# Splitting the final expert-weighted sum (phase 7) between VectorE and TensorE, with the block-0 final norm moved inside it

A Trainium2 kernel in raw Bass, reviewed for correctness before it was run.

## The reference

~~~python
import jax, jax.numpy as jnp
from jax import lax
import numpy as np
D_MODEL = 2048
BATCH = 1
SEQ = 256
DEPTH = 2
EPS = 1e-5
ROPE_THETA = 500000.0
BLOCK = 128
NEG_INF = -1e30
SWA_WINDOW = 128
A_Q_HEADS = 16
A_KV_HEADS = 4
A_HEAD_DIM = 64
A_Q_COLS = A_Q_HEADS * A_HEAD_DIM
A_KV_COLS = A_KV_HEADS * A_HEAD_DIM
B_WIDTH = 1024
CONV_WIDTH = 3
IN0_SPLITS = [A_Q_COLS, A_Q_COLS + A_KV_COLS, A_Q_COLS + 2 * A_KV_COLS,
              A_Q_COLS + 2 * A_KV_COLS + B_WIDTH, A_Q_COLS + 2 * A_KV_COLS + 2 * B_WIDTH]
IN0_COLS = A_Q_COLS + 2 * A_KV_COLS + 3 * B_WIDTH
MIX0_WIDTH = A_Q_COLS + B_WIDTH
C_Q_RANK = 512
C_HEADS = 16
C_HEAD_DIM = 128
IDX_HEADS = 16
IDX_HEAD_DIM = 64
INDEX_TOPK = 256
IN1_SPLITS = [C_Q_RANK, C_Q_RANK + C_HEAD_DIM, C_Q_RANK + 2 * C_HEAD_DIM,
              C_Q_RANK + 2 * C_HEAD_DIM + IDX_HEAD_DIM]
IN1_COLS = C_Q_RANK + 2 * C_HEAD_DIM + IDX_HEAD_DIM + IDX_HEADS
UQ_COLS = C_HEADS * C_HEAD_DIM + IDX_HEADS * IDX_HEAD_DIM
MIX1_WIDTH = C_HEADS * C_HEAD_DIM
PEER_HEADS = 8
PEER_N_KEYS = 128
PEER_EXPERTS = PEER_N_KEYS * PEER_N_KEYS
PEER_TOPK = 16
PEER_QDIM = 256
PEER_HALF = PEER_QDIM // 2
kernel_name = 'hybrid_swa_conv_dsa_peer'
def rms_norm(x, g):
    xf = x.astype(jnp.float32)
    y = xf * lax.rsqrt(jnp.mean(xf * xf, axis=-1, keepdims=True) + EPS)
    return (y * g.astype(jnp.float32)).astype(x.dtype)
def partial_rope(x, positions):
    dh = x.shape[-1]
    rot = dh // 4
    half = rot // 2
    inv = ROPE_THETA ** (-jnp.arange(half, dtype=jnp.float32) * 2.0 / rot)
    ang = positions.astype(jnp.float32)[:, :, None, None] * inv
    cos, sin = jnp.cos(ang), jnp.sin(ang)
    xf = x.astype(jnp.float32)
    x1, x2, rest = xf[..., :half], xf[..., half:rot], xf[..., rot:]
    out = jnp.concatenate([x1 * cos - x2 * sin, x2 * cos + x1 * sin, rest], axis=-1)
    return out.astype(x.dtype)
def sliding_window_gqa(q, k, v, sinks):
    Bn, S, Hq, dh = q.shape
    Hkv = k.shape[2]
    G = Hq // Hkv
    nb = S // BLOCK
    qb = q.reshape(Bn, nb, BLOCK, Hkv, G, dh)
    def band(t):
        tb = jnp.pad(t, ((0, 0), (BLOCK, 0), (0, 0), (0, 0))).reshape(Bn, nb + 1, BLOCK, Hkv, dh)
        return jnp.concatenate([tb[:, :-1], tb[:, 1:]], axis=2)
    kb, vb = band(k), band(v)
    s = jnp.einsum('bnqhgd,bnkhd->bnhgqk', qb, kb).astype(jnp.float32) * (dh ** -0.5)
    qi = jnp.arange(BLOCK)[:, None]
    kj = jnp.arange(2 * BLOCK)[None, :]
    diff = qi + BLOCK - kj
    in_win = (diff >= 0) & (diff < SWA_WINDOW)
    kpos = jnp.arange(nb)[:, None, None] * BLOCK - BLOCK + kj[None]
    valid = in_win[None] & (kpos >= 0)
    s = jnp.where(valid[None, :, None, None], s, NEG_INF)
    sink = jnp.broadcast_to(
        sinks.astype(jnp.float32).reshape(Hkv, G)[None, None, :, :, None, None],
        s.shape[:-1] + (1,))
    p = jax.nn.softmax(jnp.concatenate([s, sink], axis=-1), axis=-1)[..., :-1]
    o = jnp.einsum('bnhgqk,bnkhd->bnqhgd', p.astype(v.dtype), vb)
    return o.reshape(Bn, S, Hq * dh)
def short_gated_conv(b_gate, c_gate, h, conv_w):
    z = c_gate * h
    W = z.shape[-1]
    y = lax.conv_general_dilated(
        z, conv_w[:, None, :].astype(z.dtype), window_strides=(1,),
        padding=((CONV_WIDTH - 1, 0),), dimension_numbers=('NWC', 'WIO', 'NWC'),
        feature_group_count=W)
    return b_gate * y
def even_mixer(x, positions, norm_g, w_in, sinks, conv_w, w_out):
    Bn, S, _ = x.shape
    h = rms_norm(x, norm_g)
    q, k, v, bg, cg, hx = jnp.split(h @ w_in, IN0_SPLITS, axis=-1)
    q = partial_rope(q.reshape(Bn, S, A_Q_HEADS, A_HEAD_DIM), positions)
    k = partial_rope(k.reshape(Bn, S, A_KV_HEADS, A_HEAD_DIM), positions)
    v = v.reshape(Bn, S, A_KV_HEADS, A_HEAD_DIM)
    a_out = sliding_window_gqa(q, k, v, sinks)
    b_out = short_gated_conv(bg, cg, hx, conv_w)
    return x + jnp.concatenate([a_out, b_out], axis=-1) @ w_out
def indexed_sparse_attention(q, k, v, iq, ik, iw):
    Bn, S, H, dh = q.shape
    nb = S // BLOCK
    k_sel = min(INDEX_TOPK, S // 4)
    key_pos = jnp.arange(S)
    def blockify(t):
        return jnp.moveaxis(t.reshape((Bn, nb, BLOCK) + t.shape[2:]), 1, 0)
    def one_block(args):
        qb, iqb, iwb, qpos = args
        logits = jnp.einsum('bqhd,bsd->bqhs', iqb, ik).astype(jnp.float32)
        score = jnp.einsum('bqh,bqhs->bqs', iwb.astype(jnp.float32), jax.nn.relu(logits))
        causal = key_pos[None, :] <= qpos[:, None]
        score = jnp.where(causal[None], score, NEG_INF)
        _, idx = lax.top_k(score, k_sel)
        kg = jax.vmap(lambda kk, ii: kk[ii])(k, idx)
        vg = jax.vmap(lambda vv, ii: vv[ii])(v, idx)
        sel_valid = idx <= qpos[None, :, None]
        s = jnp.einsum('bqhd,bqkd->bqhk', qb, kg).astype(jnp.float32) * (dh ** -0.5)
        s = jnp.where(sel_valid[:, :, None, :], s, NEG_INF)
        p = jax.nn.softmax(s, axis=-1)
        return jnp.einsum('bqhk,bqkd->bqhd', p.astype(vg.dtype), vg)
    qpos_all = jnp.arange(S).reshape(nb, BLOCK)
    out = lax.map(one_block, (blockify(q), blockify(iq), blockify(iw), qpos_all))
    return jnp.moveaxis(out, 0, 1).reshape(Bn, S, H * dh)
def odd_mixer(x, positions, norm_g, w_in, g_qa, w_uq, w_out):
    Bn, S, _ = x.shape
    h = rms_norm(x, norm_g)
    cq, k, v, ik, iw = jnp.split(h @ w_in, IN1_SPLITS, axis=-1)
    uq = rms_norm(cq, g_qa) @ w_uq
    q, iq = jnp.split(uq, [C_HEADS * C_HEAD_DIM], axis=-1)
    q = partial_rope(q.reshape(Bn, S, C_HEADS, C_HEAD_DIM), positions)
    k = partial_rope(k.reshape(Bn, S, 1, C_HEAD_DIM), positions)[:, :, 0]
    iq = partial_rope(iq.reshape(Bn, S, IDX_HEADS, IDX_HEAD_DIM), positions)
    ik = partial_rope(ik.reshape(Bn, S, 1, IDX_HEAD_DIM), positions)[:, :, 0]
    iw = iw * ((IDX_HEADS ** -0.5) * (IDX_HEAD_DIM ** -0.5))
    o = indexed_sparse_attention(q, k, v, iq, ik, iw)
    return x + o @ w_out
def peer_ffn(h, w_q, sub_keys, u, v):
    Bn, S, D = h.shape
    nb = (Bn * S) // BLOCK
    hb = h.reshape(nb, BLOCK, D)
    def one_block(xb):
        q = (xb @ w_q).reshape(BLOCK, PEER_HEADS, 2, PEER_HALF)
        s = jnp.einsum('thcd,hcnd->thcn', q, sub_keys).astype(jnp.float32)
        top_s, top_i = lax.top_k(s, PEER_TOPK)
        cand_s = top_s[:, :, 0, :, None] + top_s[:, :, 1, None, :]
        cand_i = top_i[:, :, 0, :, None] * PEER_N_KEYS + top_i[:, :, 1, None, :]
        best_s, best_j = lax.top_k(cand_s.reshape(BLOCK, PEER_HEADS, -1), PEER_TOPK)
        eidx = jnp.take_along_axis(cand_i.reshape(BLOCK, PEER_HEADS, -1), best_j, axis=-1)
        g = jax.nn.softmax(best_s, axis=-1)
        ue = u[eidx]
        ve = v[eidx]
        act = jax.nn.gelu(jnp.einsum('thkd,td->thk', ue, xb).astype(jnp.float32), approximate=False)
        return jnp.einsum('thk,thkd->td', (g * act).astype(ve.dtype), ve)
    return lax.map(one_block, hb).reshape(Bn, S, D)
def setup_inputs(seed: int = 0) -> dict:
    key = jax.random.key(seed)
    ks = jax.random.split(key, 24)
    f32 = jnp.float32
    def nrm(k, shape, scale):
        return jax.random.normal(k, shape, f32) * scale
    def gain(k, n):
        return 1.0 + 0.02 * jax.random.normal(k, (n,), f32)
    return {
        'x': jax.random.normal(ks[0], (BATCH, SEQ, D_MODEL), f32),
        'positions': jnp.broadcast_to(jnp.arange(SEQ, dtype=jnp.int32), (BATCH, SEQ)),
        'norm_mix0': gain(ks[1], D_MODEL),
        'w_in0': nrm(ks[2], (D_MODEL, IN0_COLS), D_MODEL ** -0.5),
        'sinks0': nrm(ks[3], (A_Q_HEADS,), 0.5),
        'conv_w0': nrm(ks[4], (CONV_WIDTH, B_WIDTH), CONV_WIDTH ** -0.5),
        'w_out0': nrm(ks[5], (MIX0_WIDTH, D_MODEL), MIX0_WIDTH ** -0.5),
        'norm_ffn0': gain(ks[6], D_MODEL),
        'peer_wq0': nrm(ks[7], (D_MODEL, PEER_HEADS * PEER_QDIM), D_MODEL ** -0.5),
        'peer_keys0': nrm(ks[8], (PEER_HEADS, 2, PEER_N_KEYS, PEER_HALF), PEER_HALF ** -0.5),
        'peer_u0': nrm(ks[9], (PEER_EXPERTS, D_MODEL), D_MODEL ** -0.5),
        'peer_v0': nrm(ks[10], (PEER_EXPERTS, D_MODEL), 0.25),
        'norm_mix1': gain(ks[11], D_MODEL),
        'w_in1': nrm(ks[12], (D_MODEL, IN1_COLS), D_MODEL ** -0.5),
        'g_qa1': gain(ks[13], C_Q_RANK),
        'w_uq1': nrm(ks[14], (C_Q_RANK, UQ_COLS), C_Q_RANK ** -0.5),
        'w_out1': nrm(ks[15], (MIX1_WIDTH, D_MODEL), MIX1_WIDTH ** -0.5),
        'norm_ffn1': gain(ks[16], D_MODEL),
        'peer_wq1': nrm(ks[17], (D_MODEL, PEER_HEADS * PEER_QDIM), D_MODEL ** -0.5),
        'peer_keys1': nrm(ks[18], (PEER_HEADS, 2, PEER_N_KEYS, PEER_HALF), PEER_HALF ** -0.5),
        'peer_u1': nrm(ks[19], (PEER_EXPERTS, D_MODEL), D_MODEL ** -0.5),
        'peer_v1': nrm(ks[20], (PEER_EXPERTS, D_MODEL), 0.25),
        'norm_final': gain(ks[21], D_MODEL),
    }
def reference(x, positions,
              norm_mix0, w_in0, sinks0, conv_w0, w_out0,
              norm_ffn0, peer_wq0, peer_keys0, peer_u0, peer_v0,
              norm_mix1, w_in1, g_qa1, w_uq1, w_out1,
              norm_ffn1, peer_wq1, peer_keys1, peer_u1, peer_v1,
              norm_final):
    mixer_params = [(norm_mix0, w_in0, sinks0, conv_w0, w_out0),
                    (norm_mix1, w_in1, g_qa1, w_uq1, w_out1)]
    ffn_params = [(norm_ffn0, peer_wq0, peer_keys0, peer_u0, peer_v0),
                  (norm_ffn1, peer_wq1, peer_keys1, peer_u1, peer_v1)]
    for layer in range(DEPTH):
        if layer % 2 == 0:
            x = even_mixer(x, positions, *mixer_params[layer])
        else:
            x = odd_mixer(x, positions, *mixer_params[layer])
        g_ffn, wq, keys, u, v = ffn_params[layer]
        x = x + peer_ffn(rms_norm(x, g_ffn), wq, keys, u, v)
    return rms_norm(x, norm_final)
_drawn_inputs = setup_inputs
def setup_inputs(seed=0):
    import zlib
    import numpy as np
    out = dict(_drawn_inputs(seed))
    spreads = {}
    factors = {'sinks0': 3.546, 'g_qa1': 2.877, 'norm_ffn1': 3.737, 'norm_final': 2.76}
    for name, (base, spread) in spreads.items():
        noise = np.random.default_rng([zlib.crc32(name.encode()), seed]).standard_normal(out[name].shape)
        drawn = base * np.exp(spread * noise) if base else spread * noise
        out[name] = __import__('jax').numpy.asarray(drawn.astype(out[name].dtype))
    for name, factor in factors.items():
        out[name] = (out[name] * factor).astype(out[name].dtype)
    return out
~~~

## The kernel before

This version passed the check below.

Parts that the change does not touch are left out, as marked.

~~~python
from contextlib import ExitStack
import numpy as np
import concourse.bass as bass
from concourse import mybir
P = 128
D = 2048
T = 256
NB = T // P
KT_ = D // P
CH = 512
EPS = 1e-5
NEG = -1e30
TAKEN = -3e38
ROPE_THETA = 500000.0
HALF_ROT = 16
CONV_COLS = 1024
Q_RANK = 512
IN1_COLS = 848
TOPK_KEYS = 64
HEADS = 16
PEER_H = 8
PEER_K = 16
NKEY = 128
SLOTS = PEER_H * PEER_K
RING = 8
WSLOTS = 4
TRANSPOSES = [("h0", 0, 8), ("qk0", 0, 6), ("x1", 0, 3), ("keys0", 0, 4), ("x1", 1, 1), ("h1", 1, 4), ("q0", 1, 4)] + [
    (name, b, n) for b in (0, 1) for name, n in (("h2", 4), ("cq", 1), ("qk1", 7), ("keys1", 4 * (1 - b)), ("h3", 4), ("q1", 4))]
LARGE = [("in0_qkv", 0, 6, 3, 3, 0), ("in0_conv", 0, 12, 0, 0, 0), ("out0", 0, 8, 4, 0, 4)]
SMALL = [("wq0", 0, 16, 5, 5, 0), ("out0", 1, 16, 1, 0, 1), ("wq0", 1, 16, 1, 4, 0)] + [
    (name, b, *row) for b in (0, 1)
    for name, *row in (("in1", 8, 1, 2, 0), ("uq", 6, 2, 6, 0), ("out1", 16, 1, 0, 1), ("wq1", 16, 1, 4, 0))]
CONV_ORDER = (2, 3, 4, 5, 0, 1)
HALVES = 2 * len(CONV_ORDER)
CONV_BESIDE = [(2, 3), (4, 5), (6,), (7,), (8,), (9,), (10,), (11,)]
NORMS = [(0, (0, 1)), (1, (0,)), (1, (1,)), (2, (0,)), (3, (0,)), (2, (1,)), (3, (1,)),
         (4, (0,)), (4, (1,))]
SHARED = {1: 4, 3: 24, 5: 24}
DVE_COLS = 1024
XBANKS = (1, 2, 3)
DIAGS = 8
HEAD_OF_PLACE = [(0, 2, 1, 3), (0, 1, 2, 3)]
def ahead(table, name, b):
    return table[:[row[:2] for row in table].index((name, b))]
def tr_before(name, b=0):
    return sum(row[2] for row in ahead(TRANSPOSES, name, b))
def tiles_before(name, b=0):
    return sum(row[2] for row in ahead(LARGE if (name, b) in [r[:2] for r in LARGE] else SMALL, name, b))
def chunk_before(name, b=0):
    return sum(row[3] for row in ahead(LARGE + SMALL, name, b))
def copied_before(name, b=0):
    return sum(row[4] for row in ahead(LARGE + SMALL, name, b))
def added_before(name, b=0):
# ... lines 54 to 56 left out
def gains_loaded(n):
    return 1 + sum(NORMS[i][0] != NORMS[i - 1][0] for i in range(1, n + 1))
def shared_before(phase, n=0):
    return sum(SLOTS - j for p, j in SHARED.items() if p < phase) + (max(n - SHARED[phase], 0) if phase in SHARED else 0)
def norm_before(n):
    return sum(len(blocks) for _, blocks in NORMS[:n])
def program(nc, x, positions, norm_mix0, w_in0, sinks0, conv_w0, w_out0, norm_ffn0, peer_wq0,
# ... lines 64 to 69 left out
    ALU = mybir.AluOpType
    ACT = mybir.ActivationFunctionType
    AX = mybir.AxisListType
    ctx = ExitStack()
    with ctx:
        def sb(name, shape, dt=fp32):
            return ctx.enter_context(nc.sbuf_tensor(name, shape, dt))
        def sem(name):
            return ctx.enter_context(nc.semaphore(name))
        X = sb("X", [P, NB, D])
        H = sb("H", [P, NB, D])
        HT = sb("HT", [P, KT_, T])
        MT = sb("MT", [P, KT_, T])
        PR = sb("PR", [P, 9216])
        A = sb("A", [P, 4096])
# ... lines 85 to 89 left out
        KT = sb("KT", [P, 1024])
# ... lines 91 to 93 left out
        VB = sb("VB", [P, NB, P])
# ... lines 95 to 117 left out
        ps = ctx.enter_context(nc.psum_tensor("ps", [P, 8 * 512], fp32))
# ... lines 119 to 121 left out
        QKV = PR[:, 0:3072].rearrange("p (b n) -> p b n", b=NB)
        GATES = PR[:, 3072:9216].rearrange("p (g t) -> p g t", t=T)
# ... lines 124 to 126 left out
        PQT = PR[:, 0:2048].rearrange("p (g t) -> p g t", t=P)
        PKT1 = gain[:, :].rearrange("p (g n) -> p g n", n=NKEY)
        gain_rows = MTf[0:KT_, 2048:2048 + 3 * P].rearrange("p (i n) -> p i n", n=P)
        IQT = PR[:, 8192:9216].rearrange("p (g t) -> p g t", t=P)
# ... lines 131 to 136 left out
        XG = PR[:, 0:2048]
        MTB = MTf.rearrange("p (b k t) -> p b k t", b=NB, t=P)
# ... lines 139 to 142 left out
        SC = [[A[:, 0:1024], A[:, 1024:2048]], [A[:, 0:1024]] * 2]
        PT = [[A[:, 2048:3072], A[:, 3072:4096]], [A[:, 1024:2048]] * 2]
        SC, PT = ([[t.rearrange("p (h k) -> p h k", h=4) for t in pair] for pair in both] for both in (SC, PT))
        IXL = [t.rearrange("p (h k) -> p h k", h=4) for t in (A[:, 0:1024], MTf[:, 1024:2048])]
# ... lines 147 to 209 left out
        def transposes(stage, b=0):
            def pack(srcs, dst):
                return [(srcs[i:i + 4], dst(i)) for i in range(0, len(srcs), 4)]
            def cols(t, n, at=0):
                return [t[:, at + k * P:at + (k + 1) * P] for k in range(n)]
            if stage == "h0":
# ... lines 216 to 242 left out
        def _(sp):
            def load_qkv_tile(n):
                sp.dma_start(wtile(n % WSLOTS), w_in0.rearrange("(h k p) n -> h p k n", h=2, p=P)
                             [n % 2][:, :, (n // 2) * CH:(n // 2 + 1) * CH]).then_inc(w_loaded[n % WSLOTS], 16)
            sp.dma_start(X[:, 0, :], x[0, 0:P, :]).then_inc(x_loaded, 16)
            sp.dma_start(gain[:, :], gains[0].partition_broadcast(P)).then_inc(gain_loaded, 16)
# ... lines 249 to 257 left out
            for i in range(3):
                sp.dma_start(gain_rows[:, i, :], gains[2 + i].rearrange("(k p) -> k p", p=P)).then_inc(rows_loaded, 16)
            def load_chunks(n0, w, c0, chunks):
                w = w.rearrange("(h k p) n -> h p k n", h=2, p=P)
                with sp.Fori(0, chunks // 2) as i:
# ... lines 263 to 280 left out
            def load_quarters(name, b, w, tiles):
                w = w.rearrange("(q k p) n -> q p k n", q=4, p=P)
                n0 = tiles_before(name, b)
                with sp.Fori(0, 4) as i:
                    for q in range(4):
                        slot = (n0 + q) % WSLOTS
                        sp.wait_ge(s_used, i * 4 + (n0 + q + 1))
                        sp.dma_start(tiles[slot], w[q][:, :, bass.ds(i * CH, CH)]).then_inc(s_loaded[slot], 16)
            sp.wait_ge(w_used, tiles_before("out0"))
            sp.wait_ge(pv_done, 8)
            sp.wait_ge(conv_done, 1)
            load_quarters("wq0", 0, peer_wq0, tiles_l0)
            def load_rows(name, b, w, rows):
                w = w.rearrange("(k p) n -> k p n", p=P)
                n0 = tiles_before(name, b)
                for k in range(KT_):
                    slot = (n0 + k) % WSLOTS
                    sp.wait_ge(s_used, n0 + k + 1)
                    sp.dma_start(rows[slot], w[k]).then_inc(s_loaded[slot], 16)
            load_rows("out0", 1, w_out0, rows_l0)
# ... lines 301 to 328 left out
            for i in range(2):
                cols = slice(i * 1024, (i + 1) * 1024)
                sp.wait_ge(half_ready, i + 1)
                sp.dma_start(out[0, P:T, cols], H[:, 1, cols]).then_inc(out_stored, 16)
            sp.wait_ge(out_stored, 16 * 3)
        @block.gpsimd
        def _(pool):
# ... lines 336 to 369 left out
            def gather(layer, b, table, phase):
                for n in range(SLOTS):
# ... lines 372 to 375 left out
                    if at >= 0 and shared_before(at // SLOTS, at % SLOTS + 1):
                        pool.wait_ge(pe_freed, shared_before(at // SLOTS, at % SLOTS + 1))
                    pool.indirect_dma_start(ring[:, n % RING, :], None, table,
                                            bass.IndirectOffsetOnAxis(eidx[:, b, n:n + 1], 0)
                                            ).then_inc(landed[n % RING], 16)
            pool.wait_ge(w_used, sum(row[2] for row in LARGE))
            for layer in range(2):
# ... lines 383 to 388 left out
        def _(act):
# ... lines 390 to 401 left out
            def copy_transposes(stage, b=0, banks=range(8)):
                n0 = tr_before(stage, b)
                for n, (srcs, dst) in enumerate(transposes(stage, b)):
                    act.wait_ge(tr_done, n0 + n + 1)
                    nc.scalar.copy(dst, bank(banks[n], w=len(srcs) * P).rearrange("p (g n) -> p g n", n=P)).then_inc(tr_copied, 1)
            def copy_queries(name):
# ... lines 408 to 412 left out
            def copy_all_queries(layer, b):
                act.wait_ge(chunk_done, chunk_before(f"wq{layer}", b) + 1)
                for c in range(4):
                    nc.scalar.copy(Q1[:, c * CH:(c + 1) * CH], bank(c)).then_inc(chunk_copied, 1)
                copy_transposes(f"q{layer}", b)
            def relu_index(b):
# ... lines 419 to 463 left out
            def gelus(layer, b):
                act.wait_ge(dots_ready, layer * NB + b + 1)
                nc.scalar.activation(gelu[:, :], dots[:, :], ACT.Gelu).then_inc(gelu_ready, 1)
            def diagonals(phase, n0, n1):
                act.wait_ge(wgt_ready, (phase + 1) // 2)
                for n in range(n0, n1):
                    k = shared_before(phase, n)
                    if k >= DIAGS:
                        act.wait_ge(pe_freed, k - DIAGS + 1)
                    nc.scalar.activation(diag[k % DIAGS], ident[:, :], ACT.Identity,
                                         scale=wgt[:, n:n + 1]).then_inc(diag_ready, 1)
            act.wait_ge(x_loaded, 32)
            squares(0)
# ... lines 477 to 522 left out
            for b in range(NB):
# ... lines 524 to 526 left out
                act.wait_ge(chunk_done, chunk_before("in1", b) + 1)
                nc.scalar.copy(C1[:, 0:CH], bank(0)).then_inc(chunk_copied, 1)
                nc.scalar.copy(VB[:, b, :], bank(1)[:, P:2 * P])
                nc.scalar.copy(C1[:, CH:IN1_COLS], bank(1, w=IN1_COLS - CH)).then_inc(chunk_copied, 1)
                act.wait_ge(chunk_copied, copied_before("uq", b))
                nc.scalar.activation(A[:, 0:CH], C1[:, 0:CH], ACT.Square,
                                     accum_out=stat[:, 0, b:b + 1]).then_inc(cq_sq, 1)
                act.wait_ge(cq_var, b + 1)
# ... lines 535 to 537 left out
                for c in range(6):
                    if c in (0, 4):
                        act.wait_ge(chunk_done, m0 + 1 + c // 4)
                    nc.scalar.copy(UQ[:, c * CH:(c + 1) * CH], bank(c)).then_inc(chunk_copied, 1)
                copy_transposes("qk1", b)
                relu_index(b)
                for q in range(8 + 4 * b, 12 + 4 * b):
                    exps(1, q)
                    copy_out(1, q)
                if b == 0:
                    copy_transposes("keys1", b, range(4, 8))
                act.wait_ge(chunk_added, added_after("out1", b))
                squares(4 + 2 * b)
                copy_transposes("h3", b)
                gelus(b, 1 - b)
                copy_all_queries(1, b)
                diagonals(3 + 2 * b, SHARED[3 + 2 * b], 100)
                gate_exp(1, b)
                diagonals(3 + 2 * b, 100, SLOTS)
            act.wait_ge(routed, 4)
            for c in range(4):
                nc.scalar.copy(bank(c), H[:, 1, c * CH:(c + 1) * CH]).then_inc(lifted, 1)
            act.wait_ge(merged, 3)
            for c in range(4):
                nc.scalar.copy(bank(4 + c), X[:, 1, c * CH:(c + 1) * CH]).then_inc(lifted, 1)
            gelus(1, 1)
            act.wait_ge(gain_spread, 5)
            for c in range(4):
                nc.scalar.copy(last_gain[:, c * CH:(c + 1) * CH], bank(c)).then_inc(lifted, 1)
            squares(7)
            for i in range(2):
                act.wait_ge(half_summed, i + 1)
                nc.scalar.activation(H[:, 1, i * 1024:(i + 1) * 1024], last_x[:, i * 1024:(i + 1) * 1024], ACT.Square,
                                     accum_out=halves[:, i:i + 1]).then_inc(sq_done, 1)
            act.wait_ge(var_ready, 9)
            nc.scalar.activation(stat[:, 3, 1:2], stat[:, 2, 1:2], ACT.Sqrt).then_inc(root_ready, 1)
        @block.tensor
        def _(pe):
            def transpose_bank(bank0, srcs):
                for i, s in enumerate(srcs):
                    last = nc.tensor.transpose(ps[:, bank0 * 512 + i * P:bank0 * 512 + (i + 1) * P], s, ident[:, :])
                last.then_inc(tr_done, 1)
            def transpose_stage(stage, b=0, bank0=0):
                n0 = tr_before(stage, b)
                banks = transposes(stage, b)
                for n, (srcs, dst) in enumerate(banks):
                    transpose_bank(bank0 + n, srcs)
                pe.wait_ge(tr_copied, n0 + len(banks))
            def spread_gain(i, bank0):
                for k in range(KT_):
                    at = bank0 * 512 + k * P
                    last = nc.tensor.matmul(ps[:, at:at + P], gainT[:, i, k:k + 1].broadcast_to([P, P]), ident[:, :],
                                            start=True, stop=True)
                last.then_inc(gain_spread, 1)
            def chunk_ends(used, count):
                pe.wait_ge(used, count)
                pe.nop(nofuse=True).then_inc(chunk_done, 1)
            def chunk_tile(m, tile, lhs, k0, count, width=CH, tokens=None):
                for k in range(tile.shape[1]):
                    kk = k0 + k
# ... lines 598 to 607 left out
            def conv_half(n):
# ... lines 609 to 611 left out
                for g in (0, 1):
                    at = (6 + n % 2) * 512 + g * T
                    for t in range(2):
                        slot = (n0 + t) % WSLOTS
                        pe.wait_ge(w_loaded[slot], 16 * ((n0 + t) // WSLOTS + 1))
                        for k in range(8):
                            c = (n % 2 * 2 + g) * P
# ... lines 619 to 622 left out
                if n % 2:
                    pe.wait_ge(w_used, n0 + 2)
                    pe.nop(nofuse=True).then_inc(half_done, 1)
                else:
                    last.then_inc(half_done, 1)
# ... lines 628 to 659 left out
            def all_queries(layer, b, rows):
                whole_rows(f"wq{layer}", b, rows, HT1, 0)
                n0, c0 = tr_before(f"q{layer}", b), copied_before(f"wq{layer}", b)
                for n, (srcs, dst) in enumerate(transposes(f"q{layer}", b)):
# ... lines 664 to 666 left out
                    last.then_inc(tr_done, 1)
                pe.wait_ge(tr_copied, n0 + 4)
            def scores(layer, q):
                pr, b, g, nk = q % 2, (q % 8) // 4, q % 4, (q % 8) // 4 + 1
# ... lines 671 to 725 left out
            def attention1(b):
                n, q0 = tiles_before("out1", b), 8 + 4 * b
                scores(1, q0)
                for g in range(4):
# ... lines 730 to 733 left out
                    for k in range(4 * g, 4 * g + 4):
                        pe.wait_ge(s_loaded[n % WSLOTS], 16 * (n // WSLOTS + 1))
                        for c in range(4):
                            last = nc.tensor.matmul(bank(4 + c), MT1[:, k, :], rows_l1[n % WSLOTS][:, c * CH:(c + 1) * CH],
                                                    start=(k == 0), stop=(k == KT_ - 1))
                        last.then_inc(s_used, 1)
                        n += 1
                chunk_ends(s_used, WSLOTS + n)
            def weigh_part(phase):
                n0 = SHARED[phase]
                for n in range(n0, SLOTS):
                    k = shared_before(phase, n)
                    pe.wait_ge(diag_ready, k + 1)
                    pe.wait_ge(landed[n % RING], landings(phase, n))
                    for c in range(2):
                        at = DVE_COLS + c * CH
                        last = nc.tensor.matmul(bank(4 + c), diag[k % DIAGS], ring[:, n % RING, at:at + CH],
                                                start=(n == n0), stop=(n == SLOTS - 1))
                    last.then_inc(pe_freed, 1)
            def key_scores(keys, count, phase):
                for g in range(2 * PEER_H):
                    last = nc.tensor.matmul(ps[:, g * NKEY:(g + 1) * NKEY], PQT[:, g, :], keys[:, g, :],
                                            start=True, stop=True)
                last.then_inc(rs_done, 1)
                weigh_part(phase)
                pe.wait_ge(routed, count)
            def queries_and_scores():
                n, m0, c0 = tiles_before("wq0", 0), chunk_before("wq0"), copied_before("wq0")
                for i in range(2):
                    for t in range(4):
                        slot = (n + t) % WSLOTS
                        pe.wait_ge(s_loaded[slot], 16 * ((n + t) // WSLOTS + 1))
                        for k in range(4):
                            for g in (2 * i, 2 * i + 1):
                                last = nc.tensor.matmul(bank(4 * (m0 % 2) + g, w=P), tiles_l0[slot][:, k, g * P:(g + 1) * P],
                                                        HT1[:, 4 * t + k, :], start=(t == k == 0), stop=(t == k == 3))
                        if i:
                            last.then_inc(s_used, 1)
                    if i:
                        n += 4
                        chunk_ends(s_used, WSLOTS + n)
                    else:
                        last.then_inc(chunk_done, 1)
                    pe.wait_ge(chunk_copied, c0 + i + 1)
                    for g in (0, 1):
                        at = 2048 * (m0 % 2) + i * 512 + g * NKEY
                        last = nc.tensor.matmul(ps[:, at:at + NKEY], PQT[:, 2 * i + g, :], PKT0[:, 2 * i + g, :],
                                                start=True, stop=True)
                    last.then_inc(rs_done, 1)
# ... lines 783 to 796 left out
                pe.wait_ge(part_read, 3)
            pe.nop(nofuse=True).then_inc(s_used, WSLOTS)
            pe.wait_ge(consts_ready, 1)
            pe.wait_ge(h_ready, 2)
# ... lines 801 to 830 left out
            for b in range(NB):
# ... lines 832 to 880 left out
                for g in range(4):
                    if g >= 2:
                        pe.wait_ge(ix_read, 4 * b + g - 1)
                    for i in range(4):
                        h = 4 * g + HEAD_OF_PLACE[0][i]
                        r = 64 * (h % 2)
                        at = (g % 2) * 1024 + i * T
                        last = nc.tensor.matmul(ps[:, at:at + (b + 1) * P], IQT[r:r + 64, h // 2, :],
                                                KT[r:r + 64, T:T + (b + 1) * P], start=True, stop=True)
                    last.then_inc(ix_done, 1)
                    if g:
                        sum_index(g - 1)
                sum_index(3)
                pe.wait_ge(ix_read, 4 * b + 4)
                attention1(b)
                spread_gain(1, 0)
                if b == 0:
                    pe.wait_ge(keys1_loaded, 16)
                    pe.wait_ge(chunk_added, added_after("out1", b))
                    transpose_stage("keys1", b, 4)
                pe.wait_ge(h_ready, norm_before(5 + 2 * b))
                transpose_stage("h3", b)
                all_queries(1, b, rows_l1)
                key_scores(PKT1, 3 + b, 3 + 2 * b)
            pe.wait_ge(dots_ready, 4)
            spread_gain(2, 0)
        @block.vector
        def _(dve):
            steps = [0]
            V = nc.vector
            def link(ins):
                steps[0] += 1
                ins.then_inc(vec_step, 1)
                dve.wait_ge(vec_step, steps[0])
            V.memset(max8[:, :], 0.0).then_inc(ring_free, RING)
            V.memset(wgt[:, :], 0.0).then_inc(chunk_added, 2)
            def inverse_root(bs, width, summed, n_sum, var, root, n):
                st = [stat[:, i, bs] for i in range(6)]
                dve.wait_ge(summed, n_sum)
                link(V.tensor_scalar(st[1], st[0], 1.0 / width, EPS, ALU.mult, ALU.add))
                V.reciprocal(st[2], st[1]).then_inc(var, 1)
                dve.wait_ge(root, n)
                link(V.tensor_tensor(st[4], st[3], st[3], ALU.mult))
                link(V.tensor_tensor(st[4], st[4], st[1], ALU.mult))
                link(V.tensor_scalar(st[4], st[4], -0.5, 1.5, ALU.mult, ALU.add))
                link(V.tensor_tensor(st[5], st[3], st[4], ALU.mult))
            def norm(n):
                blocks = NORMS[n][1]
                inverse_root(slice(blocks[0], blocks[-1] + 1), D, sq_done, norm_before(n + 1), var_ready,
                             root_ready, n + 1)
                if n < 3:
                    dve.wait_ge(gain_loaded, 16 * gains_loaded(n))
                else:
                    dve.wait_ge(gain_spread, n - 2)
                if n == 7:
                    dve.wait_ge(lifted, 12)
                for b in blocks:
                    V.scalar_tensor_tensor(out=H[:, b, :], in0=X[:, b, :],
                                           scalar=stat[:, 5, b:b + 1],
                                           in1=gain[:, :] if n < 3 else bank(4 * (n % 2), 4) if n < 7 else last_gain, op0=ALU.mult, op1=ALU.mult).then_inc(h_ready, 1)
                dve.wait_ge(h_ready, norm_before(n + 1))
            def rope(v, cos, sin, tmp):
                _, blocks, heads, dim = v.shape
                half = dim // 8
                a, b_ = v[:, :, :, 0:half], v[:, :, :, half:2 * half]
                step = HALF_ROT // half
                shape = [P, blocks, heads, half]
                cs = cos[:, :, 0:HALF_ROT:step].unsqueeze(2).broadcast_to(shape)
                sn = sin[:, :, 0:HALF_ROT:step].unsqueeze(2).broadcast_to(shape)
                t = [tmp[:, i, 0:blocks * heads * half].rearrange("p (b h d) -> p b h d", b=blocks, h=heads)
                     for i in range(4)]
# ... lines 952 to 955 left out
                V.tensor_tensor(a, t[0], t[1], ALU.subtract)
                link(V.tensor_tensor(b_, t[2], t[3], ALU.add))
            def mask_scores(q):
                pr, g, nk = q % 2, q % 4, (q % 8) // 4 + 1
# ... lines 960 to 992 left out
            def top16(groups, vals, idxs, src, left, read=None):
# ... lines 994 to 1014 left out
                link(last)
            def experts(b, h0, heads, s, rest, cand, spare, hot, first=False, read=None):
                hs, slots = slice(h0, h0 + heads), slice(h0 * PEER_K, (h0 + heads) * PEER_K)
                n = heads * PEER_K
# ... lines 1019 to 1072 left out
            def first_route(c):
# ... lines 1074 to 1076 left out
                if c == 0:
                    for h in range(2):
                        dve.wait_ge(rs_done, h + 1)
                        s = bank(at + h, w=2 * NKEY).rearrange("p (g n) -> p g n", n=NKEY)
                        yield from experts(0, h, 1, s, rest[:, 2 * h:2 * h + 2, :], *(t[:, 0:T] for t in scratch),
                                           first=True, read=h)
                    return
                dve.wait_ge(rs_done, c + 2)
                s = bank(at ^ 4 * (c % 2)).rearrange("p (g n) -> p g n", n=NKEY)
                pieces = experts(0, 2 * c, 2, s, rest, *scratch, first=True, read=c + 1)
                for n in (5, 5, 3):
                    for _ in range(n):
                        next(pieces, None)
                    if n == 3 and c == 3:
                        gates(0, 0)
                    yield
            def dot(b, phase, i, s, to):
                dve.wait_ge(ring_free, i * PEER_K + (phase * SLOTS + s + RING))
                dve.wait_ge(landed[s % RING], i * 32 + 16 * (phase * SLOTS // RING + s // RING + 1))
                V.tensor_tensor_reduce(out=junk, in0=ring[:, s % RING, :],
                                       in1=last_h if phase == 6 else H[:, b, :], scale=1.0, scalar=0.0,
                                       op0=ALU.mult, op1=ALU.add, accum_out=to).then_inc(ring_free, 1)
            def weigh(b, phase, i, s, weight):
                dve.wait_ge(ring_free, i * PEER_K + (phase * SLOTS + s + RING))
                dve.wait_ge(landed[s % RING], i * 32 + 16 * (phase * SLOTS // RING + s // RING + 1))
                cols = DVE_COLS if i * PEER_K + s >= SHARED.get(phase, SLOTS) else D
                acc = last_x if phase == 7 else X[:, b, 0:cols]
                V.scalar_tensor_tensor(out=acc, in0=ring[:, s % RING, 0:cols], scalar=weight, in1=acc,
                                       op0=ALU.mult, op1=ALU.add).then_inc(ring_free, 1)
            def last_weigh(phase):
                n = SLOTS - 1
                dve.wait_ge(ring_free, phase * SLOTS + n + RING)
                dve.wait_ge(landed[n % RING], landings(phase, n))
                for i in range(2):
                    cols = slice(i * 1024, (i + 1) * 1024)
                    last = V.scalar_tensor_tensor(out=last_x[:, cols], in0=ring[:, n % RING, cols], scalar=wgt[:, n:n + 1],
                                                  in1=last_x[:, cols], op0=ALU.mult, op1=ALU.add)
                    last.then_inc(half_summed, 1)
                dve.wait_ge(half_summed, 2)
                dve.nop(nofuse=True).then_inc(ring_free, 1)
            def last_norm():
                dve.wait_ge(sq_done, norm_before(9) + 1)
                link(V.tensor_tensor(stat[:, 0, 1:2], halves[:, 0:1], halves[:, 1:2], ALU.add))
                inverse_root(slice(1, 2), D, sq_done, norm_before(9) + 1, var_ready, root_ready, 9)
                for i in range(2):
                    cols = slice(i * 1024, (i + 1) * 1024)
                    V.scalar_tensor_tensor(out=H[:, 1, cols], in0=last_x[:, cols], scalar=stat[:, 5, 1:2],
                                           in1=last_gain[:, cols], op0=ALU.mult, op1=ALU.mult).then_inc(half_ready, 1)
            def expert_dots(layer, b, phase, between=None):
                o = layer * NB + b
                if between:
                    for n in range(SLOTS):
                        dot(b, phase, n // PEER_K, n % PEER_K, dots[:, n:n + 1])
                        if n % 4 == 3:
                            between(n // 4)
                else:
                    with dve.Fori(0, PEER_H) as i:
                        for s in range(PEER_K):
                            if s == 0:
                                dve.wait_ge(dots_saved, i + 1)
                                dve.nop(nofuse=True)
                            dot(b, phase, i, s, dots16[:, s:s + 1])
                        dve.wait_ge(ring_free, i * PEER_K + (phase * SLOTS + PEER_K + RING))
                        V.tensor_copy(dots[:, bass.ds(i * PEER_K, PEER_K)], dots16[:, :]).then_inc(dots_saved, 1)
                    dve.wait_ge(dots_saved, PEER_H + 1)
                dve.wait_ge(ring_free, (phase + 1) * SLOTS + RING)
                V.tensor_copy(wgt[:, 0:1], dots[:, 0:1]).then_inc(dots_ready, 1)
                dve.wait_ge(gelu_ready, o + 1)
                V.tensor_tensor(wgt[:, :], gelu[:, :], gate[:, b, :], ALU.mult).then_inc(wgt_ready, 1)
                dve.wait_ge(wgt_ready, o + 1)
            def expert_sum(b, phase, between=None):
                if between:
                    for n in range(SLOTS):
                        weigh(b, phase, n // PEER_K, n % PEER_K, wgt[:, n:n + 1])
                        if n % 4 == 3:
                            between(n // 4)
                else:
                    with dve.Fori(0, PEER_H - 1) as i:
                        for s in range(PEER_K):
                            weigh(b, phase, i, s, wgt[:, bass.ds(i * PEER_K + s, 1)])
                    for n in range(SLOTS - PEER_K, SLOTS - 1):
                        weigh(b, phase, n // PEER_K, n % PEER_K, wgt[:, n:n + 1])
                    last_weigh(phase)
                dve.wait_ge(ring_free, (phase + 1) * SLOTS + RING)
                if phase in SHARED:
                    dve.wait_ge(pe_freed, shared_before(phase, SLOTS))
                    cols = X[:, b, DVE_COLS:D]
                    V.tensor_tensor(cols, part, cols, ALU.add).then_inc(merged, 1)
                    dve.wait_ge(merged, (phase + 1) // 2)
            V.memset(dots16[:, :], 0.0).then_inc(dots_saved, 1)
            norm(0)
            dve.wait_ge(small_loaded, 64)
            link(V.tensor_copy(pos_f[:, :], pos_i[:, :]))
            V.tensor_copy(sinks[:, :].rearrange("p (g o e) -> p g o e", o=2, e=2),
                          sinks_in[:, :].rearrange("p (g e o) -> p g o e", o=2, e=2))
            for i in range(HALF_ROT):
                inv = float(np.float32(ROPE_THETA) ** np.float32(-i * 2.0 / (2 * HALF_ROT)))
                last = V.tensor_scalar(ang[:, :, i], pos_f[:, :], inv, None, ALU.mult)
            link(last)
            magic = 1.5 * 2.0 ** 23
            c1 = 6.28125
            c2 = round((2 * np.pi - c1) * 2.0 ** 20) / 2.0 ** 20
            c3 = float(np.float32(2 * np.pi - c1 - c2))
            link(V.tensor_scalar(turns[:, :, :], ang[:, :, :], float(1 / (2 * np.pi)), magic, ALU.mult, ALU.add))
            link(V.tensor_scalar(turns[:, :, :], turns[:, :, :], magic, None, ALU.subtract))
            for c in (c1, c2, c3):
                link(V.scalar_tensor_tensor(out=ang[:, :, :], in0=turns[:, :, :], scalar=-c, in1=ang[:, :, :],
                                            op0=ALU.mult, op1=ALU.add))
            V.tensor_scalar(ang[:, :, :], ang[:, :, :], 3.1415925, -3.1415925, ALU.min, ALU.max).then_inc(angles_ready, 1)
            dve.wait_ge(sines_ready, 1)
            link(V.tensor_tensor(cosT[:, :, :], cosT[:, :, :], cosT[:, :, :], ALU.mult))
            link(V.tensor_scalar(cosT[:, :, :], cosT[:, :, :], -2.0, 1.0, ALU.mult, ALU.add))
            dve.wait_ge(chunk_copied, 3)
            rope(QKV[:, :, 0:1280].rearrange("p b (h d) -> p b h d", d=64), cosT[:, :, :], sinT[:, :, :], rope_tmp0)
# ... lines 1191 to 1204 left out
            for c in range(4):
                dve.wait_ge(chunk_done, m0 + c + 1)
                at = slice(c * CH, (c + 1) * CH)
                V.tensor_tensor(X[:, 0, at], bank(4 * ((m0 + c) % 2)), X[:, 0, at], ALU.add).then_inc(chunk_added, 1)
                dve.wait_ge(chunk_added, added_before("out0") + c + 1)
                V.tensor_tensor(XG[:, at], X[:, 0, at], gain[:, at], ALU.mult).then_inc(xg_ready, 1)
# ... lines 1211 to 1213 left out
            def mix_pieces(b):
# ... lines 1215 to 1246 left out
                link(V.tensor_scalar(keep[:, 0:n], score[:, 0:n], TAKEN / 2, NEG, ALU.is_gt, ALU.mult))
                V.tensor_tensor(keep[:, n - P:n], keep[:, n - P:n], band[:, P:T], ALU.add).then_inc(keep_ready, 1)
                yield
                q0 = 8 + 4 * b
# ... lines 1251 to 1256 left out
            def out_pieces(layer, b):
                dve.wait_ge(chunk_done, chunk_before(f"out{layer}", b) + 1)
                V.tensor_tensor(X[:, b, :], bank(4, 4), X[:, b, :], ALU.add).then_inc(chunk_added, 1)
                yield
                dve.wait_ge(chunk_added, added_after(f"out{layer}", b))
# ... lines 1262 to 1264 left out
            def block_pieces(b):
                yield from mix_pieces(b)
                yield
                yield from out_pieces(1, b)
            def paced(pieces, at, finish=True):
                def between(place):
                    if place in at:
                        next(pieces, None)
                    if finish and place == SLOTS // 4 - 1:
                        for _ in pieces:
                            pass
                return between
            MIX_AT = (0, 4, 7, 8, 11, 12, 13, 15, 17, 19, 21, 24, 25)
            OUT_AT = (4, 5, 7, 8, 10, 11, 13, 15, 17, 19, 21, 23, 25)
            def first_pieces():
                for c in range(1, 4):
                    yield from first_route(c)
                yield from out_pieces(0, 1)
            pieces = first_pieces()
            expert_dots(0, 0, 0, paced(pieces, tuple(range(9)) + (11, 12), finish=False))
            expert_sum(0, 1, paced(pieces, range(0, 26, 2)))
            for b in range(NB):
                pieces = block_pieces(b)
                expert_dots(b, 1 - b, 2 + 2 * b, paced(pieces, MIX_AT, finish=False))
                expert_sum(1 - b, 3 + 2 * b, paced(pieces, OUT_AT))
            dve.wait_ge(lifted, 4)
            expert_dots(1, 1, 6)
            dve.wait_ge(lifted, 8)
            norm(7)
            expert_sum(1, 7)
            last_norm()
NAMES = ["x", "positions", "norm_mix0", "w_in0", "sinks0", "conv_w0", "w_out0", "norm_ffn0", "peer_wq0",
         "peer_keys0", "peer_u0", "peer_v0", "norm_mix1", "w_in1", "g_qa1", "w_uq1", "w_out1", "norm_ffn1",
         "peer_wq1", "peer_keys1", "peer_u1", "peer_v1", "norm_final"]
def kernel(**inputs):
    import concourse.bacc as _bacc
    from concourse.bass_utils import run_bass_kernel_spmd as _run
    nc = _bacc.Bacc("TRN2", target_bir_lowering=False, num_devices=1)
    arrays, args = {}, []
    for name in NAMES:
        a = np.ascontiguousarray(inputs[name])
        arrays[f"in_{name}"] = a
        args.append(nc.dram_tensor(f"in_{name}", a.shape, mybir.dt.from_np(a.dtype), kind="ExternalInput").ap())
    args.append(nc.dram_tensor("out", (1, T, D), mybir.dt.float32, kind="ExternalOutput").ap())
# ... lines 1309 to 1312 left out
~~~

## The change

The last expert sum ran wholly on VectorE. The change gives TensorE columns 1024 to 2047, as in phases 1, 3 and 5. TensorE seeds banks 6 and 7 with X through an identity matmul and accumulates one scaled-diagonal matmul per gathered row, while VectorE keeps columns 0 to 1023 in banks 4 and 5. ScalarE supplies the 128 diagonals, with the squares of the block-0 final norm placed among them. That norm now runs late inside the sum, so its output store overlaps the remaining work.

~~~diff
--- before.py
+++ after.py
@@ -34,9 +34,9 @@
 HALVES = 2 * len(CONV_ORDER)
 CONV_BESIDE = [(2, 3), (4, 5), (6,), (7,), (8,), (9,), (10,), (11,)]
 NORMS = [(0, (0, 1)), (1, (0,)), (1, (1,)), (2, (0,)), (3, (0,)), (2, (1,)), (3, (1,)),
          (4, (0,)), (4, (1,))]
-SHARED = {1: 4, 3: 24, 5: 24}
+SHARED = {1: 4, 3: 24, 5: 24, 7: 0}
 DVE_COLS = 1024
 XBANKS = (1, 2, 3)
 DIAGS = 8
 HEAD_OF_PLACE = [(0, 2, 1, 3), (0, 1, 2, 3)]
@@ -557,17 +557,22 @@
             act.wait_ge(routed, 4)
             for c in range(4):
                 nc.scalar.copy(bank(c), H[:, 1, c * CH:(c + 1) * CH]).then_inc(lifted, 1)
             act.wait_ge(merged, 3)
-            for c in range(4):
+            for c in range(2):
                 nc.scalar.copy(bank(4 + c), X[:, 1, c * CH:(c + 1) * CH]).then_inc(lifted, 1)
             gelus(1, 1)
             act.wait_ge(gain_spread, 5)
             for c in range(4):
                 nc.scalar.copy(last_gain[:, c * CH:(c + 1) * CH], bank(c)).then_inc(lifted, 1)
+            diagonals(7, 0, 96)
             squares(7)
+            diagonals(7, 96, SLOTS)
             for i in range(2):
-                act.wait_ge(half_summed, i + 1)
+                if i:
+                    act.wait_ge(pe_freed, shared_before(8))
+                else:
+                    act.wait_ge(half_summed, 1)
                 nc.scalar.activation(H[:, 1, i * 1024:(i + 1) * 1024], last_x[:, i * 1024:(i + 1) * 1024], ACT.Square,
                                      accum_out=halves[:, i:i + 1]).then_inc(sq_done, 1)
             act.wait_ge(var_ready, 9)
             nc.scalar.activation(stat[:, 3, 1:2], stat[:, 2, 1:2], ACT.Sqrt).then_inc(root_ready, 1)
@@ -746,10 +751,12 @@
                     pe.wait_ge(diag_ready, k + 1)
                     pe.wait_ge(landed[n % RING], landings(phase, n))
                     for c in range(2):
                         at = DVE_COLS + c * CH
-                        last = nc.tensor.matmul(bank(4 + c), diag[k % DIAGS], ring[:, n % RING, at:at + CH],
-                                                start=(n == n0), stop=(n == SLOTS - 1))
+                        if phase == 7 and n == 0:
+                            nc.tensor.matmul(bank(6 + c), ident[:, :], X[:, 1, at:at + CH], start=True, stop=False)
+                        last = nc.tensor.matmul(bank((6 if phase == 7 else 4) + c), diag[k % DIAGS], ring[:, n % RING, at:at + CH],
+                                                start=(n == n0 and phase != 7), stop=(n == SLOTS - 1))
                     last.then_inc(pe_freed, 1)
             def key_scores(keys, count, phase):
                 for g in range(2 * PEER_H):
                     last = nc.tensor.matmul(ps[:, g * NKEY:(g + 1) * NKEY], PQT[:, g, :], keys[:, g, :],
@@ -903,8 +910,9 @@
                 all_queries(1, b, rows_l1)
                 key_scores(PKT1, 3 + b, 3 + 2 * b)
             pe.wait_ge(dots_ready, 4)
             spread_gain(2, 0)
+            weigh_part(7)
         @block.vector
         def _(dve):
             steps = [0]
             V = nc.vector
@@ -932,9 +940,9 @@
                     dve.wait_ge(gain_loaded, 16 * gains_loaded(n))
                 else:
                     dve.wait_ge(gain_spread, n - 2)
                 if n == 7:
-                    dve.wait_ge(lifted, 12)
+                    dve.wait_ge(lifted, 10)
                 for b in blocks:
                     V.scalar_tensor_tensor(out=H[:, b, :], in0=X[:, b, :],
                                            scalar=stat[:, 5, b:b + 1],
                                            in1=gain[:, :] if n < 3 else bank(4 * (n % 2), 4) if n < 7 else last_gain, op0=ALU.mult, op1=ALU.mult).then_inc(h_ready, 1)
@@ -1099,21 +1107,19 @@
             def weigh(b, phase, i, s, weight):
                 dve.wait_ge(ring_free, i * PEER_K + (phase * SLOTS + s + RING))
                 dve.wait_ge(landed[s % RING], i * 32 + 16 * (phase * SLOTS // RING + s // RING + 1))
                 cols = DVE_COLS if i * PEER_K + s >= SHARED.get(phase, SLOTS) else D
-                acc = last_x if phase == 7 else X[:, b, 0:cols]
+                acc = last_x[:, 0:cols] if phase == 7 else X[:, b, 0:cols]
                 V.scalar_tensor_tensor(out=acc, in0=ring[:, s % RING, 0:cols], scalar=weight, in1=acc,
                                        op0=ALU.mult, op1=ALU.add).then_inc(ring_free, 1)
             def last_weigh(phase):
                 n = SLOTS - 1
                 dve.wait_ge(ring_free, phase * SLOTS + n + RING)
                 dve.wait_ge(landed[n % RING], landings(phase, n))
-                for i in range(2):
-                    cols = slice(i * 1024, (i + 1) * 1024)
-                    last = V.scalar_tensor_tensor(out=last_x[:, cols], in0=ring[:, n % RING, cols], scalar=wgt[:, n:n + 1],
-                                                  in1=last_x[:, cols], op0=ALU.mult, op1=ALU.add)
-                    last.then_inc(half_summed, 1)
-                dve.wait_ge(half_summed, 2)
+                acc = last_x[:, 0:DVE_COLS]
+                V.scalar_tensor_tensor(out=acc, in0=ring[:, n % RING, 0:DVE_COLS], scalar=wgt[:, n:n + 1], in1=acc,
+                                       op0=ALU.mult, op1=ALU.add).then_inc(half_summed, 1)
+                dve.wait_ge(half_summed, 1)
                 dve.nop(nofuse=True).then_inc(ring_free, 1)
             def last_norm():
                 dve.wait_ge(sq_done, norm_before(9) + 1)
                 link(V.tensor_tensor(stat[:, 0, 1:2], halves[:, 0:1], halves[:, 1:2], ALU.add))
@@ -1153,13 +1159,16 @@
                 else:
                     with dve.Fori(0, PEER_H - 1) as i:
                         for s in range(PEER_K):
                             weigh(b, phase, i, s, wgt[:, bass.ds(i * PEER_K + s, 1)])
+                    norm(7)
                     for n in range(SLOTS - PEER_K, SLOTS - 1):
                         weigh(b, phase, n // PEER_K, n % PEER_K, wgt[:, n:n + 1])
                     last_weigh(phase)
                 dve.wait_ge(ring_free, (phase + 1) * SLOTS + RING)
-                if phase in SHARED:
+                if phase == 7:
+                    dve.wait_ge(pe_freed, shared_before(8))
+                elif phase in SHARED:
                     dve.wait_ge(pe_freed, shared_before(phase, SLOTS))
                     cols = X[:, b, DVE_COLS:D]
                     V.tensor_tensor(cols, part, cols, ALU.add).then_inc(merged, 1)
                     dve.wait_ge(merged, (phase + 1) // 2)
@@ -1288,10 +1297,9 @@
                 expert_dots(b, 1 - b, 2 + 2 * b, paced(pieces, MIX_AT, finish=False))
                 expert_sum(1 - b, 3 + 2 * b, paced(pieces, OUT_AT))
             dve.wait_ge(lifted, 4)
             expert_dots(1, 1, 6)
-            dve.wait_ge(lifted, 8)
-            norm(7)
+            dve.wait_ge(lifted, 6)
             expert_sum(1, 7)
             last_norm()
 NAMES = ["x", "positions", "norm_mix0", "w_in0", "sinks0", "conv_w0", "w_out0", "norm_ffn0", "peer_wq0",
          "peer_keys0", "peer_u0", "peer_v0", "norm_mix1", "w_in1", "g_qa1", "w_uq1", "w_out1", "norm_ffn1",
~~~

## The check

The check is the build for the chip, then a run in the instruction-level simulator with its race detector on. The run must end, and the outputs must be finite and agree with the reference within bounds. The ways it can end:

A. it passes
B. a data race: two accesses to the same memory (SBUF, PSUM or DRAM) that nothing orders, a PSUM bank conflict among them
C. a semaphore race: a wait that different increments can meet, or an increment or clear that is not ordered with a wait and can change what the wait sees
D. deadlock or hang: instructions wait on each other for ever, whether the build finds the cycle, the simulator stops, or the run times out
E. NaN or inf turns up in an output or on the way
F. wrong values: finite, but they differ from the reference by more than the check allows
G. a read of memory that was never written or still holds another tile's data, or an access out of bounds
H. the build refuses the kernel: no space, an operand or instruction that the hardware rules do not allow, or a check of the builder such as low-precision accumulation
I. the chip stops the program with an error

## The review, before the run

**PSUM banks.** ScalarE now lifts only banks 4 and 5 (`for c in range(2)`) after `merged` reaches 3. VectorE waits `lifted` 6 = 4 + 2 before the sum. Banks 6 and 7 belong to TensorE, whose first write comes after `pe.wait_ge(dots_ready, 4)`. Their earlier VectorE reads (`out_pieces`, norm 5) precede that increment. `spread_gain(2, 0)` uses banks 0 to 3. No two engines share a bank here unordered.

**Accumulation flags.** The identity matmul carries `start=True` for each bank. The diagonal matmuls have `start=(n == n0 and phase != 7)`, false in phase 7, so they add to a seed written by TensorE. The Trainium skill's page on PSUM names this as one way when the seed is non-zero.

**Counts.** `shared_before(7)` = 124 + 104 + 104 = 332, and `shared_before(8)` = 460. `lifted` ends at 10, matching norm(7). `half_summed` now gets one increment and every wait asks for 1. `sq_done` ends at 9 + 2 = 11, as `last_norm` expects. Both readers of banks 6 and 7 wait for `pe_freed` 460, which sits on the last matmul. These are safe.

**Who else calls the changed branch.** Only `expert_sum(1, 7)` has no `between`, so norm(7) runs once.

**Least trusted place: ScalarE's order against VectorE's and the ring.** ScalarE runs `diagonals(7, 0, 96)`, `squares(7)`, then `diagonals(7, 96, SLOTS)`.

The body of `squares` is not shown, but it must contain the wait on `var_ready` and the Sqrt. `squares(4 + 2 * b)` is followed directly by `copy_transposes("h3", b)`. Those transposes need `h_ready`, and VectorE produces it only after `dve.wait_ge(root, n)`. The only Sqrt shown apart is the one for norm 8. So `squares(7)` blocks until VectorE increments `var_ready` for the eighth time, inside norm(7).

VectorE calls norm(7) after `dve.Fori(0, PEER_H - 1)` × `PEER_K`, which is 7 × 16 = 112 weighs, rows 0 to 111.

Each row in the ring is now freed by both engines. GpSimd waits on `pe_freed` for the row that held the slot before, 8 rows earlier (`RING = 8`). Tracing the numbers:

- ScalarE issues diagonals for rows 0 to 95, so `diag_ready` = 332 + 96 = 428, and it enters `squares(7)`.
- TensorE consumes rows 0 to 95, so `pe_freed` = 428. Row 96 needs `diag_ready` 429, so TensorE stops.
- GpSimd can gather up to row 103. Row 104 takes row 96's slot and needs `pe_freed` 429, so it stops.
- VectorE weighs up to row 103. Row 104 waits for `landed[0]` to reach 6·32 + 16·(112 + 1 + 1) = 2016, that slot's 126th landing, which never comes.
- norm(7) lies eight weighs further on, so `var_ready` stays at 7 and ScalarE never issues diagonal 96.

The cycle is ScalarE → VectorE → GpSimd → TensorE → ScalarE. It depends on counts, not timing. At least 104 diagonals would have to precede `squares(7)`, or norm(7) would have to come after no more than 104 weighs. The older split at 100 in phases 3 and 5 lets VectorE reach row 107, while its last paced piece (place 25) comes after row 103, so that one clears.

**Remaining doubts.** The storage behind `diag` and `last_gain` is not shown. Both are now live in phase 7, so an overlap would be a race. The identity seed in fp32 raises no numeric worry, and the addition order changes only slightly.

Chances: A 5%, B 4%, C 1%, D 86%, E 1%, F 1%, G 1%, H 1%, I 0%.

Forecast: D

## The result

The version deadlocked.

~~~text
DeadlockException: Deadlock detected!
simulate(): machine quiescent with 6 timeline(s) still parked — deadlock:
  core 0 I-11273: parked on SemWait { wait: SyncWait { sync_type: semaphore, id: 176, ant_name: Some("diag_ready"), wait_mode: sem_ge_imm, wait_value: Some(429), wait_reg: None }, receive_overhead_ns: 12 }
  core 0 I-15470: parked on SemWait { wait: SyncWait { sync_type: semaphore, id: 160, ant_name: Some("landed0"), wait_mode: sem_ge_reg, wait_value: None, wait_reg: Some("DVE_tmp_15249") }, receive_overhead_ns: 11 }
  core 0 I-477: parked on SemWait { wait: SyncWait { sync_type: semaphore, id: 126, ant_name: Some("h_ready"), wait_mode: sem_ge_imm, wait_value: Some(9), wait_reg: None }, receive_overhead_ns: 0 }
  core 0 I-5391: parked on SemWait { wait: SyncWait { sync_type: semaphore, id: 177, ant_name: Some("pe_freed"), wait_mode: sem_ge_imm, wait_value: Some(429), wait_reg: None }, receive_overhead_ns: 8 }
  core 0 I-6934: parked on SemWait { wait: SyncWait { sync_type: semaphore, id: 124, ant_name: Some("var_ready"), wait_mode: sem_ge_imm, wait_value: Some(8), wait_reg: None }, receive_overhead_ns: 8 }
  core 0 I-6936: parked on DeviceAcquire { device: Engine { engine: Activation, component: WAIT_STAGE }, role: OTHER, parts: DeviceParts { mask: 65535, mode: 0 } }
  Core 0: ACT waits for DVE, DVE waits for PL, PL waits for PE, PE waits for ACT.
  The program has branches, so an instruction said to be still to come may never run.
  Core 0: ACT is stuck at I-6934 (Activation, kernel.py:401): var_ready (Sem124) is 7 and must be >= 8. DVE I-15341 (Reciprocal, kernel.py:929) would add 1, but comes 33 instructions after I-15470, where DVE is stuck; 1 more instruction would add to it.
  Core 0: DVE is stuck at I-15470 (FusedRegOps, just before kernel.py:1112): landed0 (Sem160) is 2000 and must be >= 2016. PL I-5392 (DMACopy, kernel.py:378) would add 16, but comes 1 instruction after I-5391, where PL is stuck; 2 more instructions would add to it.
  Core 0: PL is stuck at I-5391 (RegisterMove, just before kernel.py:378): pe_freed (Sem177) is 428 and must be >= 429. PE I-11275 (Matmult, kernel.py:757) would add 1, but comes 2 instructions after I-11273, where PE is stuck; 31 more instructions would add to it.
  Core 0: PE is stuck at I-11273 (EventSemaphore, just before kernel.py:757): diag_ready (Sem176) is 428 and must be >= 429. ACT I-6937 (Activation, kernel.py:473) would add 1, but comes 2 instructions after I-6934, where ACT is stuck; 31 more instructions would add to it.
[cut]
~~~

## The repair

A later version passed the same check. Against the failing version:

~~~diff
--- before.py
+++ after.py
@@ -558,21 +558,21 @@
             for c in range(4):
                 nc.scalar.copy(bank(c), H[:, 1, c * CH:(c + 1) * CH]).then_inc(lifted, 1)
             act.wait_ge(merged, 3)
             for c in range(2):
                 nc.scalar.copy(bank(4 + c), X[:, 1, c * CH:(c + 1) * CH]).then_inc(lifted, 1)
             gelus(1, 1)
             act.wait_ge(gain_spread, 5)
             for c in range(4):
                 nc.scalar.copy(last_gain[:, c * CH:(c + 1) * CH], bank(c)).then_inc(lifted, 1)
-            diagonals(7, 0, 96)
+            diagonals(7, 0, SLOTS - PEER_K)
             squares(7)
-            diagonals(7, 96, SLOTS)
+            diagonals(7, SLOTS - PEER_K, SLOTS)
             for i in range(2):
                 if i:
                     act.wait_ge(pe_freed, shared_before(8))
                 else:
                     act.wait_ge(half_summed, 1)
                 nc.scalar.activation(H[:, 1, i * 1024:(i + 1) * 1024], last_x[:, i * 1024:(i + 1) * 1024], ACT.Square,
                                      accum_out=halves[:, i:i + 1]).then_inc(sq_done, 1)
             act.wait_ge(var_ready, 9)
             nc.scalar.activation(stat[:, 3, 1:2], stat[:, 2, 1:2], ACT.Sqrt).then_inc(root_ready, 1)
~~~

## Why

The failing version combines two changes. Phase 7 joined `SHARED`, so each ring row is freed by TensorE as well as by VectorE. `norm(7)` moved from before the sum to after 112 weighs. ScalarE was given a split of 96, which is too small for that.

Code order on each engine:

- **ScalarE:** `diagonals(7, 0, 96)`, then `squares(7)`, then `diagonals(7, 96, SLOTS)`.
- **TensorE:** for each row in `weigh_part(7)`, `pe.wait_ge(diag_ready, k + 1)`, then the matmuls, then the `pe_freed` increment.
- **GpSimd:** for each row in `gather`, a wait on `pe_freed` for the slot's previous row, then the gather.
- **VectorE:** `dve.Fori(0, PEER_H - 1)` with 7 × 16 = 112 weighs, then `norm(7)`.

Arithmetic:

- Phases 1, 3 and 5 share 124 + 104 + 104 = 332 rows. After 96 diagonals `diag_ready` is 428.
- ScalarE then parks in `squares(7)`. The tool shows it waiting for `var_ready` 8 at 7, at kernel.py:401. The only `var_ready` increment that can come next is the reciprocal in `norm(7)`.
- TensorE finishes row 95, so `pe_freed` is 428. Row 96 needs `diag_ready` 332 + 96 + 1 = 429.
- GpSimd has gathered up to row 103. Row 104 takes row 96's slot and needs `pe_freed` 429.
- VectorE has weighed rows 0 to 103. Row 104 is trip i = 6, s = 8, slot 0. It needs `landed[0]` at 6·32 + 16·(112 + 1 + 1) = 2016 and finds 2000. `norm(7)` comes after row 111, so it is never reached.

Every semaphore value that the tool printed for these four waits matches. Its remaining counts fit too: 1 + 31 diagonals and matmul rows (96 to 127), and 1 + 2 gathers into slot 0 (rows 104, 112, 120). The wait on `h_ready` 9 is a bystander. It needs `norm_before(8)` = 9, which only `norm(7)` can complete.

The repair changes two lines. `diagonals(7, 0, SLOTS - PEER_K)` issues 112 diagonals before `squares(7)`. TensorE can then free rows 0 to 111, which allows gathers up to row 119. VectorE needs only row 111 to reach `norm(7)`. Diagonal 111 itself waits for `pe_freed` 443 − 8 + 1 = 436, which is row 103, so no new cycle forms. The second line, `diagonals(7, SLOTS - PEER_K, SLOTS)`, carries on from the new bound so that no row is issued twice.

This is a cure: the order holds by counts, whatever the timing. The least sufficient bound by this arithmetic is 104 (not run). 112 is the number of weighs in the loop (7 trips of 16) and leaves eight rows of margin.

The repair contains nothing else. Banks 6 and 7, the identity seed, the `lifted` and `half_summed` counts and the shared `pe_freed` waits stay as in the failing version, and the repaired version passed with them.

The evidence does not settle how much time the new split costs or gains.

## On a chip

The fault would hang a chip too, because four engines wait on semaphores whose increments come later in each other's instruction streams, whatever the timing. This rests on the code and on the Trainium skill's page on debugging hangs, which names an unsatisfiable set of semaphore waits as a cause. It was not run on a chip.

## The review in hindsight

The review forecast the right letter and the right cycle. The deciding step was counting how far the ring lets VectorE run past the last diagonal: "Row 104 takes row 96's slot and needs `pe_freed` 429", set against `norm(7)` after 112 weighs. Its 428, 429 and 2016 are the values the tool printed. It also inferred correctly that `squares` holds the `var_ready` wait, from `copy_transposes("h3", b)` following `squares(4 + 2 * b)` directly. The repair meets its stated minimum of 104.

One side remark is weaker than it sounds. The claim that the 100 split in phases 3 and 5 clears because the "last paced piece (place 25) comes after row 103" takes it that all the pieces are used up by then, without counting them. The passing run of the earlier version supports the conclusion, not that reason.

## What to carry to other kernels

When a ring row comes to be freed by a second engine, find how many items the producer that feeds that second engine issues before the point where it waits on the consumer for something other than a free slot, add the ring depth, and compare that with how many items the consumer must take before it raises what the wait needs. Here that was 96 + 8 = 104 against 112. When a step such as a norm is moved into a loop, move the matching split point on every engine that takes part in the handshake. Deriving both positions from the same constants keeps them in step, as `SLOTS - PEER_K` does with `PEER_H - 1` trips of `PEER_K`.
